# A change to a kernel

A Trainium2 kernel in raw Bass. Each change is traced through the code before it is run; then its result is given, and at the end why.

## The inputs

From the reference program:

~~~python
D_MODEL = 1024
BATCH = 1
SEQ = 512
DEPTH = 2
EPS = 1e-6
HEAD_DIM = 64
Q_BLOCK = 128
LRU_WIDTH = 512
LRU_BLOCKS = 8
LRU_BLOCK = LRU_WIDTH // LRU_BLOCKS
CONV_WIDTH = 4
LRU_C = 8.0
NSA_HEADS = 8
NSA_KV_GROUPS = 2
NSA_HPG = NSA_HEADS // NSA_KV_GROUPS
CMP_LEN = 32
CMP_STRIDE = 16
CMP_HIDDEN = 128
SLC_LEN = 64
SLC_TOPN = 8
WIN = 512
FORCE_SCORE = 1e4
DSA_HEADS = 16
DSA_KV_HEADS = 2
DSA_HPG = DSA_HEADS // DSA_KV_HEADS
IDX_HEADS = 8
IDX_DIM = 64
IDX_TOPK_MAX = 256
D_FF = -(-8 * D_MODEL // (3 * 256)) * 256
NSA_Q = NSA_HEADS * HEAD_DIM
NSA_KV = NSA_KV_GROUPS * HEAD_DIM
IN0_SIZES = (LRU_WIDTH, LRU_WIDTH, NSA_Q, NSA_KV, NSA_KV, NSA_KV, NSA_KV, NSA_KV, NSA_KV, NSA_HEADS * 3)
IN0 = sum(IN0_SIZES)
MIX0 = LRU_WIDTH + NSA_Q
IN1_SIZES = (DSA_HEADS * HEAD_DIM, DSA_KV_HEADS * HEAD_DIM, DSA_KV_HEADS * HEAD_DIM, IDX_HEADS * IDX_DIM, IDX_DIM, IDX_HEADS)
IN1 = sum(IN1_SIZES)
MIX1 = DSA_HEADS * HEAD_DIM
A_WIDTH = D_MODEL // 2
CHUNK = 128
BLOCK = 128
def setup_inputs(seed=0):
    out = dict(first_inputs(seed))
    for name, value in second_inputs(seed + 1).items():
        if name != "x":
            out[name + "_2"] = value
    return out
def setup_inputs(seed=0):
    import zlib
    import numpy as np
    out = dict(_drawn_inputs(seed))
    spreads = {}
    factors = {'l0_norm_mix': 3.32,
     'l0_norm_ffn': 2.95,
     'l0_mod_b': 2.993,
     'l0_conv_b': 4.936,
     'l0_lru_ba': 8.0,
     'l0_lru_bx': 8.0,
     'l0_cmp_pe_k': 7.447,
     'l0_cmp_w1_k': 2.783,
     'l0_cmp_w2_k': 2.684,
     'l1_norm_mix': 3.877,
     'l1_norm_ffn': 2.92,
     'l1_mod_b': 4.042,
     'even_norm_g_2': 3.423,
     'even_b_in_2': 3.221,
     'even_v_ln_g_2': 8.0,
     'even_v_ln_b_2': 8.0,
     'even_b_s_2': 6.364,
     'even_conv_b_2': 3.26,
     'even_conv_ln_g_2': 16.002,
     'even_conv_ln_b_2': 16.433,
     'odd_norm_g_2': 8.0,
     'ffn_norm_g_2': 3.054,
     'ffn_conv_b_2': 3.133,
     'final_norm_g_2': 8.092}
    for name, (base, spread) in spreads.items():
        noise = np.random.default_rng([zlib.crc32(name.encode()), seed]).standard_normal(out[name].shape)
        drawn = base * np.exp(spread * noise) if base else spread * noise
        out[name] = jnp.asarray(drawn.astype(out[name].dtype))
    for name, factor in factors.items():
        out[name] = (out[name] * factor).astype(out[name].dtype)
    return out
~~~

## The kernel

This version passes the check below. Parts that the changes do not touch are left out, as marked.

~~~python
from contextlib import ExitStack
import numpy as np
import concourse.bass as bass
from concourse import mybir
F32 = mybir.dt.float32
F32R = mybir.dt.float32r
ALU = mybir.AluOpType
ACT = mybir.ActivationFunctionType
AX_X = mybir.AxisListType.X
P = 128
D = 1024
T = 512
KB = D // P
QB = T // P
HD = 64
SCALE = HD ** -0.5
# ... lines 17 to 30 left out
IDX_SCALE = HD ** -0.5
# ... lines 32 to 92 left out
def build(nc, A):
    with ExitStack() as ctx:
# ... lines 95 to 104 left out
        bank = [ctx.enter_context(nc.psum_tensor(f"bank{n}", [P, 512], F32)) for n in range(8)]
        MODBANK = bank[7]
# ... lines 107 to 129 left out
        mask = sb("mask", [P, QB, T])
# ... lines 131 to 138 left out
        vdiag = sb("vdiag", [P, 4, HD])
# ... lines 140 to 169 left out
        prob = s("prob", [P, 4, T], 8)
# ... lines 171 to 179 left out
        w2 = v("w2", [P, 2, HD], 18)
# ... lines 181 to 185 left out
        lruw = s("lruw", [P, 2, LC, HD], 0)
# ... lines 187 to 262 left out
        masked_ready = sem("masked_ready")
# ... lines 264 to 266 left out
        pt_odd = sem("pt_odd")
        pv_done = sem("pv_done")
        o_done = sem("o_done")
# ... lines 270 to 333 left out
        DEV_BANK = (6, 7, 5, 4)
        block = ctx.enter_context(nc.Block())
        def col(name, n=0):
            at = COLS[name] + n
            return cols[:, at:at + 1]
        one, zero = plain[:, 0:1], plain[:, 1:2]
        H_OF = {0: 0, 1: 1, 2: 2, 3: 3, 5: 4, 7: 5, 8: 6, 9: 7}
        SQ_AT = [KB * (r - (r > 6)) for r in range(12)]
        LAST_BY_PE = (1, 2, 3, 10)
        ADD_AT = [SQ_AT[r] - KB * (r > 0) - sum(q < r for q in LAST_BY_PE) for r in range(12)]
        FOLDED = (5, 7, 8, 9)
        first, second = (h_hi, h_lo), (g_hi, g_lo)
        FOLD_IN = {5: first, 7: second, 8: second, 9: first}
        UP_FROM = (first, first, second, first)
        DOWN_FROM = (second, second, first, second)
        OUT_IN = (first, first, second)
        def gain(r, k):
            if r < 4:
                return gains[:, r * KB + k:r * KB + k + 1]
            if r == 5:
                return gain45[:, k:k + 1]
            return col({4: "final1", 7: "ffn2", 8: "odd", 9: "ffn3", 10: "final2"}[r], k)
        def shift(r, k):
            if r < 4:
                at = (r // 2) * MOD + (0 if r % 2 == 0 else 3 * KB) + k
                return modv[:, at:at + 1]
            return zero
        def out_gate(layer, ffn, n):
            if layer < 2:
                at = layer * MOD + (5 if ffn else 2) * KB + n
                return modv[:, at:at + 1]
            return one
        TURNS = ((QB - 1, 0), (QB - 2, 1))
        PAIRS0 = [(i, c, br) for both in TURNS for br in (1, 2) for c in range(4) for i in both]
        PAIRS1 = [(i, c, 0) for both in TURNS for c in range(KB) for i in both]
        N_PAIR = len(PAIRS1)
        assert len(PAIRS0) == N_PAIR
        def rows_of(b):
            return slice(HD * b, HD * b + HD)
        def q_of(run, pair, b):
            i, c, _ = pair
            return (q0, q1, q3)[run][rows_of(b), c, P * i:P * i + P]
        def k_of(run, pair, b):
            i, c, br = pair
            n = P * (i + 1)
            if run == 0:
                return (ksT, kwT)[br - 1][rows_of(b), 0:n]
            return k1[rows_of(b), 0:n] if run == 1 else k3[rows_of(b), c, 0:n]
        def place_of(pair, b):
            c = pair[1]
            return 2 * c + b
        def v_of(run, pair, b, j):
            _, c, br = pair
            if run == 0:
                return vtok0[:, j, P * (br - 1) + HD * b:P * (br - 1) + HD * b + HD]
            if run == 1:
                return v1t[:, j, HD * b:HD * b + HD]
            at = HD * place_of(pair, b)
            return v3t[:, j, at:at + HD]
        def o_of(run, pair, b):
            i, at = pair[0], HD * place_of(pair, b)
            return (orow if run == 0 else orow2)[:, i, at:at + HD]
        def both_out(run, pair):
            i, c, _ = pair
            return orow2[:, i, P * c:P * c + P].rearrange("p (b d) -> p b d", b=2)
        def block_out(run, i, f):
            return (orow if run == 0 else orow2)[:, i, P * f:P * f + P]
        ROUNDS = 2
        OT_WIDE = [2, 4, 4]
        OT_AT = [0, ROUNDS * QB, 2 * ROUNDS * QB]
        FIRST_OUT = [4, 0, 0]
        TURNED_AT = ((19, 21, 23, 25, 30, N_PAIR, N_PAIR, N_PAIR),) + ((19, 21, 23, 25, 27, 29, N_PAIR, N_PAIR),) * 2
        TURNED_AFTER = ((16,) * 4 + (28, 28, 32, 32),) + ((16,) * 4 + (24, 24, 32, 32),) * 2
        TURN_ORDER = [(i, r) for i in TURNS[0] for r in range(ROUNDS)] + [(i, r) for r in range(ROUNDS) for i in TURNS[1]]
        def other_bank(run, m):
            return TURNED_AT[run][m] == N_PAIR and m % 2 == 1
        def turned(run, m):
            of = bank[6] if other_bank(run, m) else MODBANK
            return of[:, 512 - P * OT_WIDE[run]:512]
        def same_bank_before(run, m):
# ... lines 414 to 420 stand in the diff
                if after is not None:
                    sp_.wait_ge(lo_ready, after)
                sp_.dma_start(raw[:, p % RING if slot is None else slot, :], A["panels"][p])\
                    .then_inc(raw_landed[p % RING if slot is None else slot], 16)
            def load_pair(m, after):
                sp_.wait_ge(mod_summed, after)
                sp_.dma_start(modraw[:, :, :], A["pairs"][m]).then_inc(mod_landed, 16)
            def load_first(n):
                sp_.dma_start(first_mods[n][:, :, :], A["first"][n]).then_inc(first_landed[n], 16)
            sp_.dma_start(cols[:, :], A["cols"]).then_inc(consts_landed, 16)
            sp_.dma_start(x[:, :, :], A["x"]).then_inc(x_landed, 16)
            load_first(0)
            for p in range(3):
                load_raw(p)
            for n in range(1, BATCHES):
                load_first(n)
            load_raw(3)
            sp_.dma_start(modraw[:, :, :], A["pairs"][0]).then_inc(mod_landed, 16)
            for p in range(P_FFN0):
                load_raw(p + RING, after=p + 1)
                if PAIR_AT.get(p, 0) > 0:
                    load_pair(PAIR_AT[p], summed(PAIR_AT[p] - 1))
            with sp_.Fori(0, (MOD_UNTIL - P_FFN0) // 4) as it:
                for j in range(4):
                    p = P_FFN0 + j
                    load_raw(it * 4 + (p + RING), (p + RING) % RING, it * 4 + (p + 1))
                    if p in PAIR_AT:
                        load_pair(it * 2 + PAIR_AT[p], it * 2 + summed(PAIR_AT[p] - 1))
            p_first = MOD_UNTIL + RING
            n = (N_PANELS - p_first) // 4
            with sp_.Fori(0, n) as it:
                for j in range(4):
                    load_raw(it * 4 + (p_first + j), (p_first + j) % RING, it * 4 + (p_first + j - RING + 1))
            for p in range(p_first + 4 * n, N_PANELS):
                load_raw(p, after=p - RING + 1)
        @block.gpsimd
        def _(pool):
            def split_lo(p, slot):
                pool.wait_ge(hi_ready, p + 1)
                pool.tensor_tensor(w_lo[:, slot, :], raw[:, slot, :], w_hi[:, slot, :].bitcast(F32), ALU.subtract)\
                    .then_inc(lo_ready, 1)
            def split_from(p0, n):
                with pool.Fori(0, n // RING) as it:
                    for j in range(RING):
                        split_lo(it * RING + (p0 + j), (p0 + j) % RING)
                for p in range(p0 + n // RING * RING, p0 + n):
                    split_lo(p, p % RING)
            split_from(0, P_AG)
            pool.wait_ge(layer2_landed, 48)
            pool.affine_select(out=wsT[:, :, :], in_=wsT[:, :, :], compare_op=ALU.is_ge, fill=0.0, base=0,
                               pattern=[[0, 8], [1, P]], channel_multiplier=-1).then_inc(ws_masked, 1)
            split_from(P_AG, P_TAP + RING - P_AG)
            for p in range(P_TAP + RING, P_OUT2 + RING):
                split_lo(p, p % RING)
                for k in taps_beside(p - RING):
                    pool.wait_ge(tap_made, k)
                    pool.tensor_tensor(cout[:, 1, :], cout[:, 1, :], tapped[:, k % 2, :], ALU.add).then_inc(tap_added, 1)
                    pool.drain()
            split_from(P_OUT2 + RING, N_PANELS - P_OUT2 - RING)
        @block.tensor
        def _(pe):
            def three(out, w_h, w_l, m_h, m_l, start, stop):
                pe.matmul(out, w_h, m_h, start=start, stop=False)
                pe.matmul(out, w_h, m_l, start=False, stop=False)
                return pe.matmul(out, w_l, m_h, start=False, stop=stop)
            def first_batch(n):
                pe.wait_ge(first_landed[n], 16)
                if n == 3:
                    pe.wait_ge(first_added, 1)
                for k in range(KB):
                    pe.matmul(FIRST_BANK[n][:, 0:1], first_mods[n][:, 0, P * k:P * k + P], csil[:, k:k + 1],
                              start=(k == 0), stop=(k == KB - 1))
                pe.wait_ge(mod_summed, n + 1)
                for w in range(1, 4):
                    m = pe.matmul(FIRST_BANK[n][:, w:w + 1], modsum[:, w, :], ones[:, 0:1], start=True, stop=True)
                m.then_inc(mod_used, 1)
            def mod_pair(m, summed_value, column):
                pe.wait_ge(mod_summed, summed_value)
                for w in range(2):
                    last = pe.matmul(column(w), modsum[:, 2 * (m % 2) + w, :], ones[:, 0:1], start=True, stop=True)
# ... lines 501 to 521 left out
                    if moving is not None:
                        pe.wait_ge(moving[0], moving[1] + k + 1)
                    wh, wl = w_hi[:, slot, P * k:P * k + P], w_lo[:, slot, P * k:P * k + P]
                    m = three(bank[slot][:, :], wh, wl, m_hi[:, k, :], m_lo[:, k, :], k == 0, k == nk - 1)
                m.then_inc(panel_done, 1)
            def token_panels(p):
                pe.wait_ge(lo_ready, p + 2)
                pe.wait_ge(bank_free, p - RING + 2)
                slot = p % RING
                m_hi, m_lo = second if p >= P_V3 else first
                for j in range(QB):
                    out = bank[slot + j // 2][:, 2 * P * (j % 2):2 * P * (j % 2) + 2 * P]
                    for k in range(KB):
                        wh, wl = w_hi[:, slot:slot + 2, P * k:P * k + P], w_lo[:, slot:slot + 2, P * k:P * k + P]
                        th, tl = m_hi[:, k, P * j:P * j + P], m_lo[:, k, P * j:P * j + P]
                        m = three(out, th, tl, wh, wl, k == 0, k == KB - 1)
                m.then_inc(panel_done, 2)
            def panels(p0, n, m_hi, m_lo, nk=KB, moving=None, mods=False):
                with pe.Fori(0, n // 4) as it:
                    for j in range(4):
                        panel(it * 4 + (p0 + j), (p0 + j) % RING, m_hi, m_lo, nk, moving if j == 0 else None)
                        if mods and j % 2:
                            m = PAIR_AT[p0 + j]
                            q = MOD_FIRST + 2 * m
                            mod_pair(m, it * 2 + summed(m), lambda w: mod_column(it * 4 + (q + w)))
                for p in range(p0 + n // 4 * 4, p0 + n):
                    panel(p, p % RING, m_hi, m_lo, nk)
            def with_mods(p):
                if p in PAIR_AT:
                    m = PAIR_AT[p]
                    mod_pair(m, summed(m), lambda w: mod_column(MOD_FIRST + 2 * m + w))
            def column_sums(r):
                pe.wait_ge(acc_ready, r - (r > 6))
                for j in range(QB):
                    m = pe.matmul(bank[4][:, j:j + 1], acc[:, P * j:P * j + P], ones[:, 0:1], start=True, stop=True)
                if r in LAST_BY_PE:
                    m.then_inc(seven_ready, 1)
                    pe.wait_ge(squares_ready, SQ_AT[r] + KB)
                    for j in range(QB):
                        m = pe.matmul(bank[6][:, j:j + 1], sq[:, (KB - 1) % 2, P * j:P * j + P], ones[:, 0:1],
                                      start=True, stop=True)
                m.then_inc(sums_ready, 1)
            def spread(r, to, at):
                pe.wait_ge(inverse_ready, r + 1)
                for j in range(QB):
                    m = pe.matmul(to[:, P * j:P * j + P], root[:, at + j:at + j + 1].broadcast_to((P, P)), ident[:, :],
                                  start=True, stop=True)
                m.then_inc(rstd_ready, 1)
            def rstd(r):
                column_sums(r)
                spread(r, bank[5], QB)
            def column_sums_twice():
                pe.wait_ge(acc_ready, 5)
                for w, of in enumerate((acc, acc2)):
                    for j in range(QB):
                        m = pe.matmul(bank[4][:, QB * w + j:QB * w + j + 1], of[:, P * j:P * j + P], ones[:, 0:1],
                                      start=True, stop=True)
                m.then_inc(sums_ready, 2)
            def ffn(layer, p0, r):
                f, p = FC * layer, p0
                up, down = UP_FROM[layer], DOWN_FROM[layer]
                for n, size in enumerate(PARTS):
                    begun = 0
                    if n == 0 and r in FOLDED:
                        panel(p, p % RING, *up, moving=(h_lo_ready, KB * H_OF[r]))
                        column_sums(r)
                        panel(p + 1, (p + 1) % RING, *up)
                        spread(r, bank[5], QB)
                        begun = 2
                    elif n == 0:
                        by_k(p, *up, KB * H_OF[r], range(KB))
                        panel(p + 3, (p + 3) % RING, *up)
                        for q in range(p, p + 4):
                            with_mods(q)
                        begun = 4
                    panels(p + begun, 2 * size - begun, *up, mods=p < MOD_UNTIL)
                    p += 2 * size
                    panels(p, KB, *down, size, moving=(f_lo_ready, f), mods=p < MOD_UNTIL)
                    p += KB
                    f += size
# ... lines 602 to 612 stand in the diff
                        pe.wait_ge(exp_ready, 2 * (at + n) + b + 1)
                        if n:
                            pe.wait_ge(copied, at + n)
                        for j in range(pairs_[n][0] + 1):
                            m = pe.transpose(bank[2 + b][:, P * j:P * j + P], prob[:, 2 * (n % 2) + b, P * j:P * j + P],
# ... lines 618 to 630 stand in the diff
                def turn_out(m, i, r):
                    pe.wait_ge(o_done, at + TURNED_AFTER[run][m])
                    before = OT_AT[run] + (same_bank_before(run, m)[-1] + 1 if same_bank_before(run, m) else 0)
                    if before:
                        pe.wait_ge(ot_lo, before)
                    wide, to = OT_WIDE[run], turned(run, m)
                    for f in range(wide):
                        tr = pe.transpose(to[:, P * f:P * f + P], block_out(run, i, wide * r + f), ident[:, :])
                    tr.then_inc(ot_done, 1)
                def out_part(p, ks):
                    slot, (m_hi, m_lo) = p % RING, OUT_IN[run]
                    if ks[0] == 0:
                        pe.wait_ge(lo_ready, p + 1)
                        pe.wait_ge(bank_free, p - RING + 1)
                    for k in ks:
                        m = three(bank[slot][:, :], w_hi[:, slot, P * k:P * k + P], w_lo[:, slot, P * k:P * k + P],
                                  m_hi[:, k, :], m_lo[:, k, :], k == 0, k == KB - 1)
# ... lines 648 to 657 stand in the diff
                        turn_out(m, i, r)
                values(N_PAIR - 1)
                if run == 0:
                    pe.wait_ge(y_lo, LC)
                else:
                    pe.wait_ge(ot_lo, OT_AT[run] + 6)
                out_part(p_out, range(4))
                for m, i, r in rounds_at(run, N_PAIR):
                    turn_out(m, i, r)
                out_part(p_out + 1, range(4))
                pe.wait_ge(ot_lo, OT_AT[run] + ROUNDS * QB)
                for p in (p_out, p_out + 1):
                    out_part(p, range(4, KB))
                    with_mods(p)
            pe.wait_ge(csil_ready, 1)
            pe.wait_ge(filled, 1)
            for k in range(KB):
                pe.wait_ge(squares_ready, k + 1)
                for j in range(QB):
                    m = pe.matmul(bank[j][:, 0:1], sq0[:, k, P * j:P * j + P], ones[:, 0:1], start=(k == 0), stop=(k == KB - 1))
            m.then_inc(sums_ready, 1)
            first_batch(0)
            spread(0, bank[5], QB)
            first_batch(1)
            by_k(0, h_hi, h_lo, 0, (0, 1))
            first_batch(2)
            by_k(0, h_hi, h_lo, 0, (2, 3))
            first_batch(3)
            by_k(0, h_hi, h_lo, 0, (4, 5, 6, 7))
            for p in range(3):
                with_mods(p)
            def lru_gates(c):
                pe.wait_ge(conv_ready, c + 1)
                pe.wait_ge(lru_landed, 16)
                for w in range(2):
                    for b in range(2):
                        m = pe.matmul(bank[4 + w][HD * b:HD * b + HD, :], lruw[HD * b:HD * b + HD, w, c, :],
                                      xc[HD * b:HD * b + HD, c, :], start=True, stop=True)
                m.then_inc(lgate_done, 1)
            def hidden(kv):
                pe.wait_ge(w1_landed, 16 * (3 + kv))
                pe.wait_ge(blocks_ready, kv + 1)
                for l in range(CMP_LEN):
                    for gr in range(2):
                        rows_, at = slice(HD * gr, HD * gr + HD), 64 * kv + 32 * gr
                        m = pe.matmul(bank[4 + gr][at:at + 32, 0:P], blocks[rows_, kv, l, :], w1[rows_, l, :],
                                      start=(l == 0), stop=(l == CMP_LEN - 1))
                m.then_inc(hid_done, 1)
            def gate_products():
                pe.wait_ge(gate_split, 2)
                for k in range(KB):
                    m = three(bank[5][0:24, :], wg_hi[:, k, :], wg_lo[:, k, :], h_hi[:, k, :], h_lo[:, k, :],
                              k == 0, k == KB - 1)
                m.then_inc(gate_done, 1)
            def hidden_and_gates_turned():
                pe.transpose(bank[4][:, 0:P], hidT[:, :], ident[:, :]).then_inc(hid_turned, 1)
                pe.wait_ge(gate_sig, 1)
                for j in range(QB):
                    m = pe.transpose(bank[5][:, 32 * j:32 * j + 24], gT[0:24, P * j:P * j + P], ident[0:24, 0:24])
                m.then_inc(gate_turned, 1)
            def second_layer():
                for gr in range(2):
                    pe.matmul(bank[4][HD * gr:HD * gr + HD, 32 * gr:32 * gr + 32], w2[:, 0, :],
                              hid[:, 0, 32 * gr:32 * gr + 32], start=True, stop=True)
                for r in range(4):
                    m = pe.matmul(bank[4][32 * r:32 * r + 32, 64 + HD * r:64 + HD * r + HD],
                                  hid[:, 1, 32 * (r % 2):32 * (r % 2) + 32], w2[:, 1, :], start=True, stop=True)
                m.then_inc(cmp_done, 1)
            def compressed_scores():
                for i in range(QB):
                    for c in range(4):
                        at = 256 * (i % 2) + 64 * c
                        m = pe.matmul(bank[4 + i // 2][:, at:at + 64], q0[:, c, P * i:P * i + P], kdiag[:, :],
                                      start=True, stop=True)
                m.then_inc(cs_done, 1)
            def compressed_turned():
                for half in range(2):
                    for i in range(QB):
                        m = pe.transpose(bank[4 + half][:, P * i:P * i + P],
                                         cprob[:, i, 4 * half:4 * half + 4, :].rearrange("p h n -> p (h n)"), ident[:, :])
# ... lines 738 to 805 left out
            for m in range((QB - 1) * IDX_HEADS // 2):
# ... lines 807 to 809 left out
                for b in range(2):
                    rows_ = slice(HD * b, HD * b + HD)
# ... lines 812 to 873 left out
            for c in range(4):
                pe.wait_ge(bank_free, P_U + c + 1)
                for j in range(QB):
                    for b in range(2):
                        at = HD * (2 * c + b)
                        m = pe.matmul(bank[(P_U + c) % RING][HD * b:HD * b + HD, P * j:P * j + P], v2t[:, j, at:at + HD],
# ... lines 880 to 921 left out
        def _(act):
# ... lines 923 to 937 left out
            def take_root(r, width=D):
                of = bank[4][:, 0:QB]
                if r in LAST_BY_PE:
                    act.wait_ge(eight_ready, LAST_BY_PE.index(r) + 1)
                    of = root[:, 3 * QB:4 * QB]
                else:
                    act.wait_ge(sums_ready, r + 1)
                act.activation(root[:, 0:QB], of, ACT.Sqrt, bias=EPS, scale=1.0 / width).then_inc(root_ready, 1)
# ... lines 946 to 996 left out
            def attention(run):
                pairs_, at = (PAIRS0, PAIRS1, PAIRS1)[run], N_PAIR * run
                def copy_even(n):
# ... lines 1000 to 1002 left out
                    w = P * (pairs_[n][0] + 1)
# ... lines 1004 to 1010 left out
                for n, pair in enumerate(pairs_):
# ... lines 1012 to 1014 left out
                    for b in range(2):
                        u = 2 * (at + n) + b
                        row = prob[:, 2 * (n % 2) + b, 0:w]
                        act.wait_ge(masked_ready, u + 1)
# ... lines 1019 to 1022 left out
                copy_even(N_PAIR - 1)
                for m, i, r in rounds_at(run, N_PAIR - 1) + rounds_at(run, N_PAIR):
# ... lines 1025 to 1069 left out
            for p in range(P_OUT0):
# ... lines 1071 to 1081 left out
                elif p == 7:
                    hidden_gelu(1)
                    act.dma_start(mask[:, :, :], A["causal"]).then_inc(masks_landed, 16)
# ... lines 1085 to 1128 left out
            act.dma_start(mask[:, :, :], A["dilated"]).then_inc(masks_landed, 16)
# ... lines 1130 to 1197 left out
            for p in range(P_Q3, P_V3):
# ... lines 1199 to 1204 left out
                for half in range(4):
                    of = half ^ 1
                    m = act.activation(rot[32 * half:32 * half + 32, n % 2, :], bank[p % RING][32 * of:32 * of + 32, :],
# ... lines 1208 to 1224 left out
        def _(dve):
# ... lines 1226 to 1326 left out
                    else:
                        add_square(r, n)
                for n in range(KB):
                    if n:
                        behind(n - 1)
                    add_x(p0 + n, n, out_gate(layer, is_ffn, n))
                behind(KB - 1)
                acc_done()
                if r == 5:
                    dve.sem_inc(acc_ready, 1)
            def conv3(layer, it, p, tap, out, n_col):
                name, slot = ("fw2", "fb2") if layer == 2 else ("fw3", "fb3"), p % RING
                dve.wait_ge(panel_done, it * 4 + (p + 1))
                def w(what, at):
                    a = COLS[what] + at
                    return cols[:, a:a + FC].rearrange("p (n o) -> p n o", o=1)[:, n_col, :]
                at = tap * FC
                dve.tensor_tensor(bank[slot][:, :], bank[slot][:, :], rb[:, :], MUL)
                dve.drain()
                dve.tensor_scalar(out, bank[slot][:, :], w(name[0], (TAPS_FFN - 1) * 2 * FC + at),
                                  w(name[1], at), MUL, ADD)
                for back in range(1, TAPS_FFN):
                    dve.drain()
                    m = dve.scalar_tensor_tensor(out=out[:, back:T], in0=bank[slot][:, 0:T - back],
                                                 scalar=w(name[0], (TAPS_FFN - 1 - back) * 2 * FC + at),
                                                 in1=out[:, back:T], op0=MUL, op1=ADD)
                return m
            def ffn(layer, p0, r):
                f, p = FC * layer, p0
                to_hi, to_lo = DOWN_FROM[layer]
                if layer >= 2:
                    invert_root(r)
                    dve.wait_ge(rstd_ready, r + 1)
                    dve.tensor_copy(rb[:, :], bank[5][:, :])
                for part, size in enumerate(PARTS):
                    dve.drain()
                    with dve.Fori(0, size // 2) as it:
                        for a in range(2):
                            pg, pu = p + 2 * a, p + 2 * a + 1
                            if layer < 2:
                                dve.wait_ge(silu_ready, it * 2 + (f + a + 1))
                                dve.wait_ge(panel_done, it * 4 + (pu + 1))
                                dve.tensor_tensor(prod[:, a, :], silu[:, a, :], bank[pu % RING][:, :], MUL)\
                                    .then_inc(prod_ready, 1)
                                dve.drain()
                                dve.sem_inc(bank_free, 2)
                            else:
                                n_col = it * 2 + (f - FC * layer + a)
                                conv3(layer, it, pg, 0, cgate[:, a, :], n_col).then_inc(bank_free, 1)
                                dve.drain()
                                dve.sem_inc(cgate_ready, 1)
                                conv3(layer, it, pu, 1, cval[:, :], n_col).then_inc(bank_free, 1)
                                dve.drain()
                                dve.wait_ge(silu_ready, it * 2 + (f + a + 1))
                                dve.tensor_tensor(prod[:, a, :], silu[:, a, :], cval[:, :], MUL).then_inc(prod_ready, 1)
                                dve.drain()
                            dve.wait_ge(f_hi_ready, it * 2 + (f + a + 1))
                            dve.tensor_tensor(to_lo[:, it * 2 + a, :], prod[:, a, :], to_hi[:, it * 2 + a, :].bitcast(F32), SUB)\
                                .then_inc(f_lo_ready, 1)
                            if p < MOD_UNTIL:
                                m = PAIR_AT[pu + AHEAD]
                                sum_pair(m, it * 32 + 16 * (m + 1), it * 2 + (summed(m) - 2))
                        dve.drain()
                    p += 2 * size
                    f += size
                    if part < len(PARTS) - 1:
                        for n in range(KB):
                            sum_mods(p + n + AHEAD)
                            add_x(p + n, n, out_gate(layer, True, n))
                    elif layer in (0, 3):
                        project(layer, p, r + 1, True)
                    else:
                        project_folded(layer, p, 5 if layer == 1 else 8, True)
                    p += KB
            def attention(run, beside=None, times=0):
                pairs_, at = (PAIRS0, PAIRS1, PAIRS1)[run], N_PAIR * run
                half = N_PAIR // 2 - 1
                def masked(n, b):
                    i, u = pairs_[n][0], 2 * (at + n) + b
                    w = P * (i + 1)
# ... lines 1407 to 1413 stand in the diff
                    dve.wait_ge(pt_done, 2 * (at + n) + 2)
                    if n >= 2:
                        dve.wait_ge(pv_done, at + n - 1)
                    w = P * (pairs_[n][0] + 1)
                    dve.tensor_copy(probT[:, 2 * (n % 2) + 1, 0:w], bank[3][:, 0:w]).then_inc(pt_odd, 1)
                def invert(n):
                    u = 2 * (at + n) % 64
                    dve.wait_ge(exp_ready, 2 * (at + n) + 2)
                    dve.reciprocal(stat[:, 2, u:u + 2], stat[:, 1, u:u + 2])
                def output(n):
                    u = 2 * (at + n) % 64
                    i, c, br = pairs_[n]
                    factor = stat[:, 2, u:u + 2]
                    dve.drain()
                    if run == 0:
                        gate = small[:, i, :].rearrange("p (b c n) -> p c n b", b=2, n=3)[:, c, br, :]
# ... lines 1430 to 1436 stand in the diff
                            m = dve.scalar_tensor_tensor(out=o, in0=of[:, HD * b:HD * b + HD], scalar=factor[:, b:b + 1], in1=o,
                                                         op0=MUL, op1=ADD)
                    else:
                        m = dve.tensor_tensor(both_out(run, pairs_[n]), of.rearrange("p (b d) -> p b d", b=2),
                                              factor.rearrange("p (b o) -> p b o", o=1).broadcast_to((P, 2, HD)), MUL)
                    m.then_inc(o_done, 1)
                def out_low(m, i, r):
                    wide = OT_WIDE[run]
                    f = FIRST_OUT[run] + wide * r
                    dve.wait_ge(ot_hi, OT_AT[run] + m + 1)
                    to_hi, to_lo = OUT_IN[run]
                    dve.tensor_tensor(to_lo[:, f:f + wide, P * i:P * i + P],
                                      turned(run, m).rearrange("p (f t) -> p f t", f=wide),
                                      to_hi[:, f:f + wide, P * i:P * i + P].bitcast(F32), SUB).then_inc(ot_lo, 1)
                for n in range(N_PAIR):
                    for b in range(2):
                        masked(n, b)
                    if n:
                        copy_odd(n - 1)
                        invert(n - 1)
                    if n >= 2:
                        output(n - 2)
                    if n < half:
                        for _ in range((n + 1) * times // half - n * times // half):
                            beside()
                    for m, ii, r in rounds_at(run, n - 2):
                        out_low(m, ii, r)
                copy_odd(N_PAIR - 1)
                invert(N_PAIR - 1)
                output(N_PAIR - 2)
                for m, ii, r in rounds_at(run, N_PAIR - 2) + rounds_at(run, N_PAIR - 1):
                    out_low(m, ii, r)
                output(N_PAIR - 1)
                for m, ii, r in rounds_at(run, N_PAIR):
                    out_low(m, ii, r)
                dve.drain()
            def add_mods(a, b):
                dve.wait_ge(mod_used, pairs_used(b))
                at = COLS["modb"]
                dve.tensor_tensor(modv[:, a:b], MODBANK[:, a:b], cols[:, at + a:at + b], ADD)
                dve.drain()
            def set_gains(r):
                at = (r // 2) * MOD + (1 if r % 2 == 0 else 4) * KB
                own = COLS[("g0mix", "g0ffn", "g1mix", "g1ffn")[r]]
                dve.scalar_tensor_tensor(out=gains[:, KB * r:KB * r + KB], in0=modv[:, at:at + KB], scalar=1.0,
                                         in1=cols[:, own:own + KB], op0=ADD, op1=MUL)
                dve.drain()
            def weighted(blocks_, n, to, used):
                w = blocks_.rearrange("p n (k m) -> p n k m", m=P)
                part = CHAIN[:, 0:n * P].rearrange("p (n m) -> p n m", m=P)
                dve.tensor_scalar(part, w[:, :, 0, :], csil[:, 0:1], None, MUL)
                for k in range(1, KB):
                    dve.drain()
                    if k == KB - 1 and used is not None:
                        dve.wait_ge(mod_used, used)
                    m = dve.scalar_tensor_tensor(out=part if k < KB - 1 else to, in0=w[:, :, k, :], scalar=csil[:, k:k + 1],
                                                 in1=part, op0=MUL, op1=ADD)
                m.then_inc(mod_summed, 1)
                dve.drain()
            def sum_first(n):
                dve.wait_ge(first_landed[n], 16)
                weighted(first_mods[n][:, 1:4, :], 3, modsum[:, 1:4, :], n if n else None)
            def sum_pair(m, landed, used):
                dve.wait_ge(mod_landed, landed)
                at = 2 * (m % 2)
                weighted(modraw[:, :, :], 2, modsum[:, at:at + 2, :], used)
            def sum_mods(p):
                if p in PAIR_AT:
                    m = PAIR_AT[p]
                    sum_pair(m, 16 * (m + 1), max(BATCHES, summed(m) - 2))
            dve.memset(ones[:, :], 1.0)
            dve.memset(plain[:, 0:1], 1.0)
            dve.memset(plain[:, 1:2], 0.0)
            dve.drain()
            dve.sem_inc(filled, 1)
            lam = cols[:, COLS["lam"]:COLS["lam"] + LC]
            dve.wait_ge(consts_landed, 32)
            dve.tensor_scalar(sp[:, 2, :], lam, -1.0, None, MUL)
            dve.drain()
            dve.tensor_tensor(sp[:, 0, :], sp[:, 2, :], lam, ALU.max).then_inc(filled, 1)
# ... lines 1517 to 1613 left out
            def diagonals():
                dve.wait_ge(cmp_done, 1)
                for gr in range(2):
                    rows_ = slice(HD * gr, HD * gr + HD)
                    dve.tensor_copy(kdiag[rows_, 32 * gr:32 * gr + 32], bank[4][rows_, 32 * gr:32 * gr + 32])
                for r in range(4):
                    rows_ = slice(32 * r, 32 * r + 32)
                    dve.tensor_copy(vdiag[rows_, r, :], bank[4][rows_, 64 + HD * r:64 + HD * r + HD])
# ... lines 1622 to 1651 left out
            def compressed_out(i):
                dve.wait_ge(cpv_done, i + 1)
                dve.tensor_tensor(orow[:, i, :].rearrange("p (c b d) -> p c b d", b=2, d=HD),
                                  bank[4 + i % 2][:, :].rearrange("p (c b d) -> p c b d", b=2, d=HD),
                                  gated[:, i, :].rearrange("p (c b o) -> p c b o", b=2, o=1).broadcast_to((P, 4, 2, HD)),
# ... lines 1657 to 1736 left out
            for n in range((QB - 1) * IDX_HEADS):
# ... lines 1738 to 1742 left out
                dve.scalar_tensor_tensor(out=score, in0=irel[:, n % 4, 0:w], scalar=small[:, i, hh:hh + 1],
                                         in1=mask[:, i, 0:w] if hh == 0 else score, op0=MUL, op1=ADD)\
# ... lines 1745 to 1747 left out
            def pick():
# ... lines 1749 to 1754 left out
                if n == TOPK // 8 - 1:
                    dve.tensor_scalar(mask[:, i, 0:P * (i + 1)], score, TAKEN / 1.5, NEG, ALU.is_gt, MUL)
# ... lines 1757 to 1950 left out
def pairs(w, n_pairs):
    return np.ascontiguousarray(w.reshape(w.shape[0], 2, n_pairs, HD).transpose(0, 2, 1, 3).reshape(w.shape[0], -1))
# ... lines 1953 to 1955 left out
    g, u, out, at = panel_arrays(wg), panel_arrays(wu), [], 0
    for size in PARTS:
        both = np.stack([g[at:at + size], u[at:at + size]], axis=1).reshape(2 * size, P, KB * P)
# ... lines 1959 to 1961 left out
def laid_out(a):
# ... lines 1963 to 2013 left out
    w1 = np.stack([f["l0_cmp_w1_k"], f["l0_cmp_w1_v"]]).reshape(2, CMP_LEN, HD, P).transpose(0, 2, 1, 3)
# ... lines 2015 to 2018 left out
    lru = np.zeros((2, HD, 2, LC, HD), np.float32)
    for b in range(2):
        for w_, name in enumerate(("l0_lru_wa", "l0_lru_wx")):
            lru[b, :, w_] = f[name].reshape(LC, 2, HD, HD)[:, b].transpose(1, 0, 2)
    out["lruw"] = lru.reshape(P, 2, LC, HD)
# ... lines 2024 to 2027 left out
    out["bs"] = np.broadcast_to(bs, (4, 2, HD, P)).transpose(1, 2, 0, 3).reshape(P, 4, P)
# ... lines 2029 to 2039 left out
    half = HD // 2
# ... lines 2041 to 2058 left out
~~~

## The check

Each version is built for the chip and then run in the instruction-level simulator with its race detector on. The run must end, and the outputs must be finite and agree with the reference within bounds. A version can fail by a data race, a semaphore race, a deadlock, NaN or inf, wrong values, a read of memory that it has not written, or a refusal by the build. The simulator fills memory that was never written with NaN and refuses most reads of bytes that still belong to an earlier tile.

## Change 1, to the kernel above

~~~diff
--- before.py
+++ after.py
@@ -414,7 +414,8 @@
             return [q for q in range(m) if other_bank(run, q) == other_bank(run, m)]
         def rounds_at(run, n):
             return [(m, i, r) for m, (i, r) in enumerate(TURN_ORDER) if TURNED_AT[run][m] == n]
-        SBANK = (0, 1, 6)
+        SBANK = (0, 1, 5, 6)
+        VBANK = 4
         @block.sync
         def _(sp_):
             def load_raw(p, slot=None, after=None):
@@ -602,11 +603,11 @@
             def attention(run, p_out):
                 pairs_, at = (PAIRS0, PAIRS1, PAIRS1)[run], N_PAIR * run
                 def scores(n):
-                    if n:
-                        pe.wait_ge(masked_ready, 2 * (at + n) - 1)
+                    if n >= 2:
+                        pe.wait_ge(masked_ready, 2 * (at + n) - 2)
                     w = P * (pairs_[n][0] + 1)
                     for b in range(2):
-                        pe.matmul(bank[SBANK[(2 * n + b) % 3]][:, 0:w], q_of(run, pairs_[n], b), k_of(run, pairs_[n], b),
+                        pe.matmul(bank[SBANK[(2 * n + b) % 4]][:, 0:w], q_of(run, pairs_[n], b), k_of(run, pairs_[n], b),
                                   start=True, stop=True).then_inc(score_ready, 1)
                 def turn(n):
                     for b, copied in enumerate((pt_even, pt_odd)):
@@ -618,13 +619,13 @@
                                              ident[:, :])
                         m.then_inc(pt_done, 1)
                 def values(n):
-                    if n >= 2:
-                        pe.wait_ge(o_done, at + n - 1)
+                    if n:
+                        pe.wait_ge(o_done, at + n)
                     last = pairs_[n][0]
                     for b, copied in enumerate((pt_even, pt_odd)):
                         pe.wait_ge(copied, at + n + 1)
                         for j in range(last + 1):
-                            m = pe.matmul(bank[4 + n % 2][:, HD * b:HD * b + HD],
+                            m = pe.matmul(bank[VBANK][:, HD * b:HD * b + HD],
                                           probT[:, 2 * (n % 2) + b, P * j:P * j + P], v_of(run, pairs_[n], b, j),
                                           start=(j == 0), stop=(j == last))
                     m.then_inc(pv_done, 1)
@@ -648,10 +649,11 @@
                     if ks[-1] == KB - 1:
                         m.then_inc(panel_done, 1)
                 scores(0)
+                scores(1)
                 for n in range(N_PAIR):
-                    if n + 1 < N_PAIR:
-                        scores(n + 1)
                     turn(n)
+                    if n + 2 < N_PAIR:
+                        scores(n + 2)
                     if n:
                         values(n - 1)
                     for m, i, r in rounds_at(run, n):
@@ -1407,7 +1409,7 @@
                     dve.wait_ge(score_ready, u + 1)
                     if n >= 2:
                         dve.wait_ge(pt_done, u - 3)
-                    dve.tensor_tensor_reduce(prob[:, 2 * (n % 2) + b, 0:w], bank[SBANK[(2 * n + b) % 3]][:, 0:w], mask[:, i, 0:w],
+                    dve.tensor_tensor_reduce(prob[:, 2 * (n % 2) + b, 0:w], bank[SBANK[(2 * n + b) % 4]][:, 0:w], mask[:, i, 0:w],
                                              -SCALE, HIGHEST, ADD, ALU.min, stat[:, 0, u % 64:u % 64 + 1])\
                         .then_inc(masked_ready, 1)
                 def copy_odd(n):
@@ -1430,7 +1432,7 @@
                         dve.tensor_tensor(factor, factor, gate, MUL)
                         dve.drain()
                     dve.wait_ge(pv_done, at + n + 1)
-                    of = bank[4 + n % 2][:, 0:2 * HD]
+                    of = bank[VBANK][:, 0:2 * HD]
                     if run == 0:
                         for b in range(2):
                             o = o_of(run, pairs_[n], b)
~~~

### Trace

1. The diff, hunk by hunk.
- `SBANK` goes from `(0, 1, 6)` to `(0, 1, 5, 6)`, and `VBANK = 4` is new. PSUM banks 4, 5 and 6 are affected.
- `scores(n)`: the wait on `masked_ready` changes from `2*(at+n)-1` for n>=1 to `2*(at+n)-2` for n>=2. The bank index becomes modulo 4.
- `values(n)`: the wait on `o_done` changes from `at+n-1` for n>=2 to `at+n` for n>=1. The output moves from `bank[4 + n % 2]` to `bank[4]`.
- PE order: `scores(0)`, `scores(1)`, then `turn(n)`, `scores(n+2)`, `values(n-1)`.
- DVE `masked` reads with modulo 4.
- DVE `output` reads `bank[VBANK]`.

2. Score banks. Unit u = 2n+b gives pair 0 banks 0 and 1, pair 1 banks 5 and 6, pair 2 banks 0 and 1, and pair 31 (units 62, 63) banks 5 and 6. Producer and reader use the same expression `SBANK[(2 * n + b) % 4]`, so they agree for every n. Each score row is at most 512 fp32, which is one bank.

3. Is a score bank reused too early inside one run? Pair n overwrites pair n-2. The last unit of pair n-2 is 2(n-2)+1 = 2n-3, which brings `masked_ready` to 2(at+n)-2. For n=2, at=0 the wait is 2, for n=16 it is 30, and for n=31 it is 60. Both units of pair n-2 have been read by then. The line `pe.wait_ge(masked_ready, 2 * (at + n) - 2)` closes this.

4. Value bank. `values(0)` has no wait on `o_done`. `values(1)` waits `o_done >= at+1`, meaning output(0) has completed. `values(31)` waits `at+31`, meaning output(30). Each `output(n)` puts `.then_inc(o_done, 1)` on its last instruction. In run 0 there are two `scalar_tensor_tensor` instructions and the increment is on the second; VectorE is a strict FIFO. The single buffer is guarded against the read that precedes it. The two halves b=0 and b=1 share bank 4, and the second `start` clears written bits only, after the first group has ended; its data stays.

5. Can the tighter `o_done` wait close a cycle? At PE iteration n, `values(n-1)` needs output(n-2). DVE reaches it in its iteration n after `masked(n)`, `copy_odd(n-1)` and `invert(n-1)`. `masked(n)` needs score n, issued at PE iteration n-2, and `pt_done` u-3, set by turn(n-2). `copy_odd(n-1)` needs turn(n-1) and, for n-1>=2, `pv_done >= at+n-2`, set by values(n-3). output(n-2) needs `pv_done >= at+n-1`, set by values(n-2) at PE iteration n-1. All of these precede values(n-1) in PE order. For n=1, values(0) needs nothing from `o_done`. No cycle is found.

6. Does `scores(n+2)` behind `turn(n)` stall? It waits `masked_ready >= 2*(at+n)+2`. `turn(n)` has already waited `exp_ready` for both units of pair n, and the printed ACT loop waits `masked_ready, u + 1` before each unit. For n=29 it issues pair 31, and for n=30 the guard `n + 2 < N_PAIR` stops it. All 32 pairs are issued once.

7. Tail. DVE runs output(30), the rounds, then output(31). PE runs `values(31)` after its loop and waits `o_done >= at+31`, which output(30) supplies. output(30) needs `pv_done` from values(30), issued at PE iteration 31. The `out_low` calls between output(30) and output(31) are those of `rounds_at` 30 and 31; in run 0, m=4 is turned at 30. It depends on `turn_out` at PE iteration 30, waiting `o_done >= 28`, which output(27) gives at DVE iteration 29. No block follows.

8. Turns that use bank 6. `other_bank` is true for odd m turned at `N_PAIR`, so m=5 and m=7 in run 0 write bank 6. For m=5 the wait is only `o_done >= at+28`. Unit 63 lies in bank 6 and is read by masked(31,1). Turn(31) waited `exp_ready` of that unit, so the read is finished before the PE reaches the transpose. This closes.

9. Entry of each run. Old code: `scores(1)` first waited `masked_ready >= 2*at+1`. So the first write to bank 6 came after DVE had executed masked(0,0), hence after every earlier DVE instruction. Bank 5 was first written by `values(1)`, at iteration 2 after turn(2). New code: `scores(0)` and `scores(1)` issue together with no wait between them, so banks 5 and 6 are written before anything in this run has been masked.

10. Who last read bank 5 before run 0? `compressed_out(i)` reads `bank[4 + i % 2]` on DVE, so i=3 reads bank 5 after `cpv_done >= 4`. `lru_gates(c)` also writes `bank[4 + w]`, bank 5 for w=1, and some engine must read it afterwards. In the old code both reads on DVE were behind the `masked_ready` gate, since masked(0,0) follows compressed_out(3) if that comes before the accumulating outputs, as `in1=o` requires. In the new code, is there another wait before `scores(1)`? None stands inside `attention`. The call site and what precedes it are left out.

11. Run 1. The index products precede `attention(1)`, and DVE reads `irel` and then runs `pick`. The banks of those products are left out. The old gate put `scores(1)` behind masked(0,0), and so behind the index work that DVE does before `attention(1)`. The new order lets the PE write banks 5 and 6 while that work is still under way, if those banks hold index products. The printed lines do not decide it.

12. Run 2. The last printed use of bank 5 is `spread` followed by DVE's copy into `rb`. Scaled projections would be expected to depend on that copy, but the q3 and k3 producers are partly left out. `DEV_BANK` names 6, 7, 5, 4 and its users are left out too.

13. What an unordered entry would be. The PE would write bank 5 while DVE or ACT still reads it. The Trainium skill's PSUM page says that two engines on one bank and quadrant at once collide, whatever the columns, and that the chip does not arbitrate. Queue order on the PE gives no order against a DVE read. The hazard is therefore a data race.

14. Weighing. The steady state, the tail, the tightened value wait and the turns in bank 6 all close. The entry does not close in the printed lines: a gate on `masked_ready` was removed, and bank 5 moved from the late `values(1)` to the early `scores(1)`. Unseen waits for queries, keys or free banks may still cover it. The forecast is a data race on bank 5, most likely at the entry of run 0 or run 1, with a pass nearly as possible.

Verdict before the run: it fails with a data race (chance of passing: 45 in 100).

### Result

The version passed the check. It also gave the right result on a Trainium2 chip.

## Why change 1 passed

A near version failed with a data race:

~~~text
PsumBankConflict: PSUM bank conflict (core 0): DVE READ(bank4) and the earlier PE WRITE(bank4) both use PSUM bank 4, partitions 0-31, and nothing orders them: the earlier instruction is PE instruction #827 and engine DVE is only synchronized with PE instructions through #815.
Prior Instruction I-1474 :  PE Matmult wait:S[pt_odd]>=2 out=[dt.float32@bank4_set+192:[[512, 128], [1, 64]]] in=[dt.float32@vtok0_111_set+64:[[1024, 128], [1, 64]], dt.float32@probT_97_set+1536:[[2048, 128], [1, 128]]] start_tensor_calc=True stop_tensor_calc=True tile_size=(128, 128) tile_position=(0, 0)  update:S[pv_done]++1
[cut]
~~~

From that version to this one:

~~~diff
--- before.py
+++ after.py
@@ -416,6 +416,5 @@
             return [(m, i, r) for m, (i, r) in enumerate(TURN_ORDER) if TURNED_AT[run][m] == n]
         SBANK = (0, 1, 5, 6)
-        def values_of(n):
-            return bank[4][:, 2 * HD * (n % 2):2 * HD * (n % 2) + 2 * HD]
+        VBANK = 4
         @block.sync
         def _(sp_):
@@ -621,11 +620,11 @@
                         m.then_inc(pt_done, 1)
                 def values(n):
-                    if n >= 2:
-                        pe.wait_ge(o_done, at + n - 1)
+                    if n:
+                        pe.wait_ge(o_done, at + n)
                     last = pairs_[n][0]
                     for b, copied in enumerate((pt_even, pt_odd)):
                         pe.wait_ge(copied, at + n + 1)
                         for j in range(last + 1):
-                            m = pe.matmul(values_of(n)[:, HD * b:HD * b + HD],
+                            m = pe.matmul(bank[VBANK][:, HD * b:HD * b + HD],
                                           probT[:, 2 * (n % 2) + b, P * j:P * j + P], v_of(run, pairs_[n], b, j),
                                           start=(j == 0), stop=(j == last))
@@ -1434,5 +1433,5 @@
                         dve.drain()
                     dve.wait_ge(pv_done, at + n + 1)
-                    of = values_of(n)
+                    of = bank[VBANK][:, 0:2 * HD]
                     if run == 0:
                         for b in range(2):
~~~

The easiest place to break is the single value bank. `values(n)` writes `bank[VBANK]`, which `output(n-1)` reads on DVE. The wait `pe.wait_ge(o_done, at + n)` holds `values(n)` until `output(n-1)` has incremented `o_done`. In the other direction, `dve.wait_ge(pv_done, at + n + 1)` holds the read until the values are written.

The near version put the two parities in different columns of bank 4 and kept `pe.wait_ge(o_done, at + n - 1)`, starting at n >= 2. Its message names a PE write at `bank4_set+192` waiting on `pt_odd` >= 2. That is n = 1, b = 1, since 128 + 64 = 192. Pair 0 has i = 3 and pair 1 has i = 0. After the last matmul of `values(0)` come 8 transposes of `turn(2)`, 2 score matmuls and 2 value matmuls, which make 12 and fit #815 to #827. The DVE read is therefore likely `output(0)`.

The deciding rule is in the message and on the Trainium skill's PSUM page: two engines conflict by bank and quadrant, so disjoint columns do not separate them.

The score side holds by `pe.wait_ge(masked_ready, 2 * (at + n) - 2)`, which covers both units of pair n-2.

The trace in hindsight. The forecast was wrong. Steps 9 to 12 correctly saw that `scores(0)` and `scores(1)` now issue with no printed wait between them. Step 14 then turned that open question into a race, assuming that nothing ahead of the call orders the last readers of banks 5 and 6. The call sites and much of the code before them are left out, so the printed lines supported neither a race nor its absence there. The checked run reported none.

One part of the entry could be closed from print and no step did so. `out_low` may read bank 6 at the end of a run, and `pe.wait_ge(ot_lo, OT_AT[run] + ROUNDS * QB)` makes the PE wait for all eight `out_low` reads of the run, those of bank 6 among them, before the next run.

Step 4 reached the right guard but tested only that it suffices. It did not say that the old distance of two would collide in one bank whatever the columns. Step 10 also speaks of both reads of bank 5 as DVE reads, but no printed line shows which engine reads the result of `lru_gates`. The counts in steps 2 to 8 recount correctly.

To carry over. When a double buffer over two PSUM banks is folded into one bank, check that each PE write waits for the immediately preceding read by the other engine, because separate columns do not help. A removed entry gate whose possible replacements are left out is an open question, not a fault found.
